# A change to a kernel

A Trainium2 kernel in raw Bass. Each change is traced through the code before it is run; then its result is given, and at the end why.

## The inputs

From the reference program:

~~~python
D_MODEL = 1024
BATCH = 1
SEQ = 1024
DEPTH = 2
DEC_BATCH = 8
DEC_SEQ = 8
PAST_LEN = 2048
PAGE_SIZE = 128
N_A_LAYERS = DEPTH // 2
N_B_LAYERS = DEPTH - N_A_LAYERS
A_HEADS = 8
A_DQK = D_MODEL // 16
A_DV = D_MODEL // A_HEADS
A_CHUNK = 64
A_F_BIAS_LO = 3.0
A_F_BIAS_HI = 6.0
B_HEADS = 8
B_D_NOPE = 128
B_D_ROPE = 64
B_D_V = 128
B_KV_RANK = D_MODEL // 4
B_Q_RANK = D_MODEL // 2
Q_BLOCK = 128
ROPE_THETA = 10000.0
ATTN_SCALE = (B_D_NOPE + B_D_ROPE) ** -0.5
N_EXPERTS = 16
N_GROUPS = 4
EXPERTS_PER_GROUP = N_EXPERTS // N_GROUPS
TOP_K = 2
D_EXPERT = D_MODEL // 2
MOE_BLOCK = 128
ALPHA = (2 * DEPTH) ** 0.25
BETA = (8 * DEPTH) ** -0.25
EPS = 1e-6
kernel_name = 'yoco_mlstm_mla_grouped_moe_decoder_step'
f32 = jnp.float32
~~~

The reference program's inputs, by name, type and shape:

~~~text
x_prompt: float32 [1, 1024, 1024]
x_sample: float32 [8, 8, 1024]
cache_latent: float32 [160, 128, 256]
cache_krope: float32 [160, 128, 64]
page_table: int32 [8, 16]
state_C: float32 [1, 8, 8, 64, 128]
state_n: float32 [1, 8, 8, 64]
state_m: float32 [1, 8, 8]
c_prompt: float32 [1, 1024]
c_sample: float32 [8, 1024]
ada_w: float32 [2, 1024, 6144]
ada_b: float32 [2, 6144]
ln_g: float32 [2, 2, 1024]
ln_b: float32 [2, 2, 1024]
a_w_in: float32 [1, 1024, 3088]
a_b_gates: float32 [1, 16]
a_norm_g: float32 [1, 1024]
a_w_out: float32 [1, 1024, 1024]
b_w_kv_a: float32 [1024, 320]
b_kv_norm_g: float32 [256]
b_w_uk: float32 [256, 8, 128]
b_w_uv: float32 [256, 8, 128]
b_w_dq: float32 [1, 1024, 512]
b_q_norm_g: float32 [1, 512]
b_w_uq: float32 [1, 512, 1536]
b_w_o: float32 [1, 1024, 1024]
router_w: float32 [1024, 16]
router_b: float32 [16]
e_w_gate: float32 [2, 16, 1024, 512]
e_w_up: float32 [2, 16, 1024, 512]
e_w_down: float32 [2, 16, 512, 1024]
~~~

## The kernel

This version passes the check below. Parts that the changes do not touch are left out, as marked.

~~~python
from contextlib import ExitStack
import math
import numpy as np
import concourse.bass as bass
from concourse import mybir
F32 = mybir.dt.float32
F32R = mybir.dt.float32r
I32 = mybir.dt.int32
ALU = mybir.AluOpType
ACT = mybir.ActivationFunctionType
AX = mybir.AxisListType.X
P = 128
D = 1024
KD = D // P
HALF = 512
SEQ = 1024
BATCHES, STEPS = 8, 8
NSAMP = BATCHES * STEPS
N = SEQ + NSAMP
PT = SEQ // P
TILES = PT + 1
# ... lines 22 to 28 left out
KVR, ROPE, QR = 256, 64, 512
# ... lines 30 to 41 left out
SCALE = float(NOPE + ROPE) ** -0.5
# ... lines 43 to 46 left out
def rows_of(t):
    return NSAMP if t is TILES - 1 else P
def load_mods(eng, g, dst, layer, which, sample, sem):
# ... lines 50 to 56 left out
def stage_front(nc, g):
# ... lines 58 to 60 left out
    with nc.cleanup_on_exit(), ExitStack() as ctx:
        def sb(n, s, d=F32):
            return ctx.enter_context(nc.sbuf_tensor(f"in_{n}", s, d))
# ... lines 64 to 66 left out
        shift, scale, h = sb("shift", [P, 2, D]), sb("scale", [P, 2, D]), sb("h", [P, D])
# ... lines 68 to 82 left out
        s_mods, s_gw, s_gh, s_gl, s_h, s_T, s_hh, s_hl, s_hi, s_lo, s_mm, s_ev, s_gm, s_ge = (sem(x) for x in (
# ... lines 84 to 131 left out
        def _(sp):
# ... lines 133 to 158 left out
            PIECES = GROUPS_AFTER * KD
            piece = 0
            for c in range(CHUNKS):
                for t in range(TILES):
                    n, slot = rows_of(t), t % 2 if t < PT else 2
                    if c == 1 and t == 0:
                        sp.wait_ge(s_h, TILES)
# ... lines 166 to 203 left out
        def upper(act, c, i, par):
            act.wait_ge(s_raw[par], 16 * (KD // 2) * c + 16 * i + 16)
            nc.scalar.copy(wh[:, c % 2, bass.ds(i * 2 + par, 1), :].rearrange("p o n -> p (o n)"), raw[:, par, :]
                           ).then_inc(s_hi, 1)
        def lower(v, c, i, par):
            v.wait_ge(s_hi, KD * c + i * 2 + par + 1)
            at = (slice(None), c % 2, bass.ds(i * 2 + par, 1), slice(None))
            nc.vector.tensor_tensor(wl[at].rearrange("p o n -> p (o n)"), raw[:, par, :],
                                    wh[at].rearrange("p o n -> p (o n)").bitcast(F32), ALU.subtract).then_inc(s_lo, 1)
        @block.vector
        def _(v):
# ... lines 215 to 222 left out
            def modulate(t, n, z):
# ... lines 224 to 230 left out
                v.sem_inc(s_h, 1)
# ... lines 232 to 417 left out
        def _(pe):
# ... lines 419 to 436 left out
            def turn(t, n):
                pe.wait_ge(s_h, t + 1)
                if t > 0:
                    pe.wait_ge(s_hl, t)
                    pe.sem_inc(s_turning, 1)
                for k in range(KD):
                    mm = T.transpose(psT[:, k, 0:n], h[0:n, k * P:(k + 1) * P], g.ident[0:n, 0:n])
                mm.then_inc(s_T, 1)
# ... lines 445 to 451 left out
            def job(c, odd, t):
                n, slot = rows_of(t), t % 2 if t < PT else 2
                pe.wait_ge(s_ev, c * TILES + t)
                product(ps[0:n, slot, :], t, n, wh[:, odd], wl[:, odd]).then_inc(s_mm, 1)
# ... lines 456 to 458 left out
            for t in range(TILES):
# ... lines 460 to 464 left out
                else:
                    product(ps[:, 0, :], 0, P, wh[:, 0], wl[:, 0]).then_inc(s_mm, 1)
                pe.wait_ge(s_ge, t + 1)
                product(psG[0:rows_of(t), t % 2, 0:GATES], t, rows_of(t), gh, gl).then_inc(s_gm, 1)
# ... lines 469 to 484 left out
            def turn_back():
# ... lines 486 to 492 left out
                T.matmul(psG[:, 1, 0:H * NC], g.ones[0:H, :], decd[:], start=True, stop=True).then_inc(s_back, 1)
# ... lines 494 to 513 left out
        def _(act):
# ... lines 515 to 519 left out
            nc.scalar.activation(ex[:], cT[:], ACT.Exp, scale=-1.0).then_inc(s_exp, 1)
            act.wait_ge(s_gw, 16)
            nc.scalar.copy(gh[:], graw[:]).then_inc(s_gh, 1)
# ... lines 523 to 525 left out
            def leave(c, t, i, slot, n):
                act.wait_ge(s_mm, TILES * c + t + 1)
# ... lines 528 to 576 left out
def stage_mlstm(nc, g):
    ORDER = (0, PT) + tuple(range(1, PT))
    LAST = len(ORDER) - 1
    S = ORDER.index(PT)
    with nc.cleanup_on_exit(), ExitStack() as ctx:
        def sb(n, s, d=F32):
            return ctx.enter_context(nc.sbuf_tensor(f"m_{n}", s, d))
# ... lines 584 to 637 left out
        def _(sp):
            def rows(i, dst, src, sems):
                t, s, sample = at(i)
# ... lines 641 to 646 left out
            def early(i):
                t, s, sample = at(i)
# ... lines 649 to 693 left out
        def _(pe):
            T = nc.tensor
            def turn(i):
                t, s, _ = at(i)
                pe.wait_ge(s_qk[s], loads(i))
                if i >= 1:
                    pe.wait_ge(s_P, i)
                for z in range(2):
                    for p in range(PAIRS):
                        mm = T.transpose(psT[:, z, p * P:(p + 1) * P],
                                         qk[:, s, z * HALF + p * P:z * HALF + (p + 1) * P], g.ident[:])
                mm.then_inc(s_T, 1)
# ... lines 706 to 744 left out
            def products(i):
                t, s, sample = at(i)
# ... lines 747 to 808 left out
        def _(po):
# ... lines 810 to 822 left out
            def queries(i):
                t, s, sample = at(i)
# ... lines 825 to 834 left out
            def causal(i):
                t, s, sample = at(i)
# ... lines 837 to 887 left out
        def _(act):
# ... lines 889 to 897 left out
            def exponentials(i):
                t, s, sample = at(i)
# ... lines 900 to 910 left out
            def by_batch():
# ... lines 912 to 914 left out
                for z in range(2):
                    A.activation(qz[:, :, z, :], qsT[:, s, :, :].rearrange("p a t -> p (a t)").rearrange(
                        "p (h k) -> p h k", h=H), ACT.Copy, scale=g.zmask[:, z:z + 1])
                    A.activation(kwz[:, :, z, :], kw[:, s, :].rearrange("p (h k) -> p h k", h=H), ACT.Copy,
                                 scale=g.zmask[:, z:z + 1])
                act.drain()
                act.sem_inc(s_byz, 1)
            def keep(i):
# ... lines 923 to 926 left out
                for b in range(2):
                    A.copy(num[:, s, b:6:2, :], psN[:, b, 0:3 * AUG].rearrange("p (h v) -> p h v", h=3))
                A.copy(num[:, s, 6:8, :], psN[:, 2, 0:2 * AUG].rearrange("p (h v) -> p h v", h=2))
                act.drain()
                act.sem_inc(s_Nc, 1)
            def keep_y(i, a):
                t, s, sample = at(i)
                act.wait_ge(s_Y, 2 * i + a + 1)
                if sample:
                    A.copy(g.mixT[:, 4 * a:4 * a + 4, SEQ:N].rearrange("p k (a b) -> p k a b", b=16),
                           psY[:].rearrange("p k (a b) -> p k a b", b=32)[:, :, :, 0:16]).then_inc(s_Yc, 1)
                else:
                    A.copy(g.mixT[:, 4 * a:4 * a + 4, t * P:(t + 1) * P], psY[:]).then_inc(s_Yc, 1)
            def decay(i):
                z = sample_part(i)
                act.wait_ge(s_N, S + 1)
                for h in range(H):
                    c = A.activation(Cs[:, z, h, :], Cs[:, z, h, :], ACT.Copy, scale=g.decayS[:, z, h:h + 1])
# ... lines 945 to 949 left out
            for i in range(LAST + 1):
# ... lines 951 to 957 left out
                if i + 1 == S:
                    act.wait_ge(s_qzt, 1)
                    for z in range(2):
                        A.copy(qzT[:, 4 * z:4 * z + 4, :], psU[:, z, :].rearrange("p (h t) -> p h t", h=4))
# ... lines 962 to 972 left out
        def _(v):
# ... lines 974 to 997 left out
            def states(i):
                t = ORDER[i]
# ... lines 1000 to 1061 left out
def stage_out_proj(nc, g, layer, weight, x_prompt, x_sample, norm=None):
    with nc.cleanup_on_exit(), ExitStack() as ctx:
        def sb(n, s, d=F32):
            return ctx.enter_context(nc.sbuf_tensor(f"o{layer}_{n}", s, d))
# ... lines 1066 to 1075 left out
        gate, scale, shift = sb("gate", [P, D]), sb("scale", [P, D]), sb("shift", [P, D])
        h2 = sb("h2", [P, 2, D])
        hT = sb("hT", [P, KD, P])
        shiftS = sb("shift_sample", [P, D])
        land = [raw[:, 0, :], raw[:, 1, :], h2[:, 0, :], h2[:, 1, :], hT[:].rearrange("p k t -> p (k t)"), z[:, :],
# ... lines 1081 to 1085 left out
        s_hi, s_lo, s_ld, s_gate, s_rw, s_ng, s_mh, s_ml, s_Y, s_read, s_var, s_sd, s_h2, s_T, s_hT, s_R, s_done = (
            sem(x) for x in ("w_upper", "w_lower", "side_loaded", "gate_loaded", "router_loaded", "norm_loaded", "mix_upper",
                             "mix_lower", "y_summed", "y_read", "variance", "deviation", "h2_ready", "h2_turned", "h2T_ready",
# ... lines 1089 to 1096 left out
        def _(sp):
# ... lines 1098 to 1111 left out
            load_mods(sp, g, scale, layer, SCALE2, False, s_ld)
# ... lines 1113 to 1120 left out
            for t in range(TILES):
                n = rows_of(t)
# ... lines 1123 to 1127 left out
        def _(pe):
            T = nc.tensor
            def project(t, ks):
                n, par = rows_of(t), t % 2
                if ks[0] == 0:
                    pe.wait_ge(s_ml, t + 1)
                    if t >= 2:
                        pe.wait_ge(s_read, t - 1)
                for k in ks:
                    if t == 0:
                        pe.wait_ge(s_lo, k + 1)
                    up, lw = mh[:, par, k, 0:n], ml[:, par, k, 0:n]
                    for c in range(2):
                        dst, cols = ps[0:n, par, c * HALF:(c + 1) * HALF], slice(c * HALF, (c + 1) * HALF)
                        T.matmul(dst, up, wh[:, k, cols], start=(k == 0), stop=False)
                        T.matmul(dst, up, wl[:, k, cols], start=False, stop=False)
                        mm = T.matmul(dst, lw, wh[:, k, cols], start=False, stop=(k == KD - 1))
                if ks[-1] == KD - 1:
                    mm.then_inc(s_Y, 1)
            def turn(t):
                n = rows_of(t)
                pe.wait_ge(s_h2, t + 1)
                if t >= 1:
                    pe.wait_ge(s_hT, t)
                for k in range(KD):
                    mm = T.transpose(psT[:, k, 0:n], h2[0:n, t % 2, k * P:(k + 1) * P], g.ident[0:n, 0:n])
                mm.then_inc(s_T, 1)
            def logits(t):
                n = rows_of(t)
                pe.wait_ge(s_hT, t + 1)
# ... lines 1158 to 1161 left out
                for k in range(KD):
                    mm = T.matmul(psR[0:n, 0:E], hT[:, k, 0:n], rw[:, k, :], start=(k == 0), stop=(k == KD - 1))
                mm.then_inc(s_R, 1)
            project(0, range(KD))
            project(1, range(KD))
            for t in range(TILES - 2):
                project(t + 2, range(KD // 2))
                turn(t)
                project(t + 2, range(KD // 2, KD))
                logits(t)
            for t in (LAST - 1, LAST):
                turn(t)
                logits(t)
        @block.scalar
        def _(act):
            S = nc.scalar
            def upper(t):
                n, par = rows_of(t), t % 2
                if t >= 2:
                    act.wait_ge(s_Y, t - 1)
                S.copy(mh[:, par, :, 0:n], g.mixT[:, :, t * P:t * P + n]).then_inc(s_mh, 1)
            def deviation(t):
                n = rows_of(t)
                act.wait_ge(s_var, t + 1)
                S.activation(sd[0:n, :], sd[0:n, :], ACT.Sqrt).then_inc(s_sd, 1)
            def copy_turned(t):
                n = rows_of(t)
                act.wait_ge(s_T, t + 1)
                for j in range(2):
                    c = S.copy(hT[:, j * 4:j * 4 + 4, 0:n], psT[:, j * 4:j * 4 + 4, 0:n])
                c.then_inc(s_hT, 1)
            def logits_out(t):
                n = rows_of(t)
                act.wait_ge(s_R, t + 1)
                S.copy(g.logits[0:n, t, :], psR[0:n, 0:E]).then_inc(s_done, 1)
            upper(0)
            if norm is not None:
                act.wait_ge(s_ng, 16)
            for k in range(KD):
                act.wait_ge(s_w[k], 16)
                if norm is not None:
                    S.activation(wh[:, k, :], land[k], ACT.Copy, scale=ng[:, k:k + 1]).then_inc(s_hi, 1)
                else:
                    S.copy(wh[:, k, :], land[k]).then_inc(s_hi, 1)
            upper(1)
            for t in range(TILES):
                if t >= 2:
                    logits_out(t - 2)
                if t + 2 < TILES:
                    upper(t + 2)
                deviation(t)
# ... lines 1213 to 1218 left out
        def _(v):
            V = nc.vector
            V.memset(g.logits[:], 0.0)
            def lower(t):
                n, par = rows_of(t), t % 2
                v.wait_ge(s_mh, t + 1)
                V.tensor_tensor(ml[:, par, :, 0:n], g.mixT[:, :, t * P:t * P + n], mh[:, par, :, 0:n].bitcast(F32),
                                ALU.subtract).then_inc(s_ml, 1)
            def normalise(t):
                n, par = rows_of(t), t % 2
# ... lines 1229 to 1231 left out
                if t + 2 < TILES:
                    lower(t + 2)
# ... lines 1234 to 1249 left out
            def finish_x(t):
                n = rows_of(t)
# ... lines 1252 to 1255 left out
            def h2_of(t, source, factor, add, plus):
                n, o = rows_of(t), h2[0:rows_of(t), t % 2, :]
# ... lines 1258 to 1263 left out
            lower(0)
# ... lines 1265 to 1271 left out
            lower(1)
            v.wait_ge(s_gate, 16)
            for t in range(PT):
# ... lines 1275 to 1278 left out
                h2_of(t, g.x[:, t, :], scale, shift, 1.0)
# ... lines 1280 to 1292 left out
def stage_experts(nc, g, layer):
    with nc.cleanup_on_exit(), ExitStack() as ctx:
        def sb(n, s, d=F32):
            return ctx.enter_context(nc.sbuf_tensor(f"e{layer}_{n}", s, d))
# ... lines 1297 to 1299 left out
        PIECES = 4
# ... lines 1301 to 1413 left out
        def _(pe):
            T = nc.tensor
            def turn_x(b):
                pe.wait_ge(s_x, 16 * b + 16)
                for k in range(KD):
                    mm = T.transpose(psX[:, k, :], xg[:, k * P:(k + 1) * P], g.ident[:])
                mm.then_inc(s_xt, 1)
            def piece(out, upper, lower, z, c, n, w):
                for i in range(n):
                    k = c * n + i
                    cols = w(k)
                    T.matmul(out, upper[:, k, :], wh[:, z, cols], start=k == 0, stop=False)
                    T.matmul(out, upper[:, k, :], wl[:, z, cols], start=False, stop=False)
                    mm = T.matmul(out, lower[:, k, :], wh[:, z, cols], start=False, stop=k == PIECES * n - 1)
# ... lines 1428 to 1445 left out
            def turn_hidden(b):
                pe.wait_ge(s_hid, b + 2)
                for f in range(FT):
                    mm = T.transpose(psH[:, f, :], hid[:, f * P:(f + 1) * P], g.ident[:])
# ... lines 1450 to 1472 left out
            T.matmul(psY[:, 1, 0:TILES * E], g.ones[:], b2, start=True, stop=True).then_inc(s_cnt, 1)
# ... lines 1474 to 1489 left out
        def _(act):
            S = nc.scalar
            def upper(z, b, pieces=range(PIECES)):
                act.wait_ge(s_raw[z], b * 16 + 16)
                for c in pieces:
                    S.copy(wh[:, z, c * PC:(c + 1) * PC], raw[:, z, c * PC:(c + 1) * PC]).then_inc(s_hi[z], 1)
            def renew(z, b, fresh, used, pieces=range(PIECES)):
                with act.If(fresh > 0):
                    act.wait_ge(s_used[z], used)
                    upper(z, b, pieces)
# ... lines 1500 to 1502 left out
            def copy_x(half):
                S.copy(xh[:, half * 4:half * 4 + 4, :], psX[:, half * 4:half * 4 + 4, :]).then_inc(s_xh, 1)
# ... lines 1505 to 1507 left out
            def copy_hidden(b):
                act.wait_ge(s_ht, b + 1)
                S.copy(hh[:], psH[:]).then_inc(s_hh, 1)
            def store(b):
                act.wait_ge(s_used[DOWN], b + 2)
                act.wait_ge(s_st, 16 * b + 32)
                for z in range(2):
                    S.copy(y[:, z * HALF:(z + 1) * HALF], psY[:, z, :])
# ... lines 1516 to 1539 left out
            S.activation(sc[:], g.logits[:], ACT.Exp, scale=-1.0).then_inc(s_e, 1)
            upper(GATE, 0)
            upper(UP, 0)
# ... lines 1543 to 1568 left out
        def _(v):
            V = nc.vector
            def lower(z, b, pieces=range(PIECES)):
                for c in pieces:
                    v.wait_ge(s_hi[z], b * PIECES + PIECES + c + 1)
                    at = slice(c * PC, (c + 1) * PC)
                    V.tensor_tensor(wl[:, z, at], raw[:, z, at], wh[:, z, at].bitcast(F32), ALU.subtract
                                    ).then_inc(s_lo[z], 1)
            def renew(z, b, fresh, pieces=range(PIECES)):
                with v.If(fresh > 0):
                    lower(z, b, pieces)
# ... lines 1580 to 1756 left out
            lower(GATE, 0)
            lower_x(0, 0)
            lower_x(0, 1)
            lower(UP, 0)
# ... lines 1761 to 1765 left out
def stage_combine(nc, g, layer, last):
    with nc.cleanup_on_exit(), ExitStack() as ctx:
        def sb(n, s, d=F32):
            return ctx.enter_context(nc.sbuf_tensor(f"c{layer}_{n}", s, d))
# ... lines 1770 to 1776 left out
        s_ld, s_mods, s_first, s_both, s_gated, s_var, s_sd, s_off, s_norm, s_x, s_st = (sem(x) for x in (
            "side_loaded", "mods_loaded", "first_weighted", "both_summed", "gated", "variance", "deviation",
# ... lines 1779 to 1797 left out
        def _(po):
            def gather(t):
                n, par = rows_of(t), t % 2
# ... lines 1801 to 1807 left out
            for t in range(TILES):
                n = rows_of(t)
                po.wait_ge(s_both, t + 1)
                z = zr[0:n, t % RING, :]
                nc.gpsimd.tensor_tensor(z, z, gate[0:n, t // PT, :], ALU.mult).then_inc(s_gated, 1)
# ... lines 1813 to 1815 left out
        def _(act):
            def first(t):
                n, par = rows_of(t), t % 2
# ... lines 1819 to 1821 left out
                nc.scalar.activation(zr[0:n, t % RING, :], ya[0:n, par, :], ACT.Copy,
                                     scale=g.weight[0:n, 0, t:t + 1]).then_inc(s_first, 1)
            first(0)
            first(1)
            for t in range(TILES):
                n, par = rows_of(t), t % 2
# ... lines 1828 to 1830 left out
                nc.scalar.activation(sd[0:n, par:par + 1], sd[0:n, par:par + 1], ACT.Sqrt).then_inc(s_sd, 1)
                act.wait_ge(s_off, t + 1)
                z = zr[0:n, t % RING, :]
                nc.scalar.activation(z, z, ACT.Identity, bias=off[0:n, par:par + 1], scale=sd[0:n, par:par + 1]
                                     ).then_inc(s_norm, 1)
        @block.vector
        def _(v):
            V = nc.vector
            v.wait_ge(s_ld, 32)
            def both(t):
                n, z = rows_of(t), zr[0:rows_of(t), t % RING, :]
# ... lines 1842 to 1844 left out
            def finish(t):
                n, z = rows_of(t), zr[0:rows_of(t), t % RING, :]
# ... lines 1847 to 1851 left out
            for t in range(TILES):
                n, par, z = rows_of(t), t % 2, zr[0:rows_of(t), t % RING, :]
                if t + 1 < TILES:
                    both(t + 1)
                v.wait_ge(s_gated, t + 1)
# ... lines 1857 to 1870 left out
                V.tensor_scalar(off[0:n, par:par + 1], mv[0:n, 0:1], s, -1.0, ALU.mult, ALU.mult).then_inc(s_off, 1)
            finish(TILES - 1)
# ... lines 1873 to 1880 stand in the diff
            return ctx.enter_context(nc.sbuf_tensor(f"l_{n}", s, d))
        def sem(n):
# ... lines 1883 to 1894 left out
        wdq = y[:].rearrange("p a b d -> p (a b d)").rearrange("p (k n) -> p k n", k=KD)
        lg, lb, gate = sb("lg", [P, D]), sb("lb", [P, D]), sb("gate", [P, D])
        x_sample = gate[0:NSAMP, :]
        scale, shift = sb("scale", [P, D]), sb("shift", [P, D])
        gateS = shift
        hT = shift[:, 0:KD * NSAMP].rearrange("p (k t) -> p k t", k=KD)
# ... lines 1901 to 1903 left out
        junk = sb("squares", [P, QR])
        rows, feat, gain = sb("rows", [4 * KD, P]), sb("features", [P, 4, KD]), sb("gain", [P, KD])
        both_rows, ones = sb("bias_rows", [33, KVA + QR], F32R), sb("ones33", [33, P], F32R)
# ... lines 1907 to 1911 left out
        psQ = ctx.enter_context(nc.psum_tensor("l_psQ", [P, 2, HALF], F32))
# ... lines 1913 to 1918 left out
        s_gate, s_gateS, s_ln, s_mods, s_side, s_wdq = (sem(x) for x in (
            "gate_loaded", "gate_sample_loaded", "norm_loaded", "mods_loaded", "side_loaded", "wdq_loaded"))
        s_first, s_gated, s_mid, s_var, s_dev, s_off, s_zn, s_h = (sem(x) for x in (
            "first_weighted", "gated", "y_used", "variance", "deviation", "offset_ready", "normalised_x",
            "h_ready"))
        s_g = [sem("rows_gathered0"), sem("rows_gathered1")]
        s_T, s_xh, s_xl, s_mm, s_ss, s_ms, s_root, s_nrm, s_post, s_out, s_cql, s_hT, s_hTc = (sem(x) for x in (
            "turned", "x_upper", "x_lower", "projected", "squares_summed", "mean_squares", "roots", "normalised",
            "latents_turned", "latents_out", "cq_lower", "h_turned", "h_copied"))
# ... lines 1928 to 1935 stand in the diff
                                     g.mods[0:1, (6 + SHIFT1) * D:(7 + SHIFT1) * D])):
                sp.dma_start(rows[j * KD:(j + 1) * KD, :], src.rearrange("o (k p) -> (o k) p", p=P)).then_inc(s_v, 16)
# ... lines 1938 to 1943 left out
            load_mods(sp, g, gateS, 0, GATE2, True, s_gateS)
            load_mods(sp, g, scale, 1, SCALE1, True, s_mods)
# ... lines 1946 to 1964 stand in the diff
                if i >= 1:
                    keep(i - 1)
# ... lines 1967 to 1975 left out
            sp.wait_ge(s_kept[0], 16 * (PT // 2 + 1))
            sp.wait_ge(s_kept[1], 16 * (PT // 2))
# ... lines 1978 to 1984 stand in the diff
                                                 ).then_inc(s_g[i % 2], 16)
            gather(0)
# ... lines 1987 to 1991 left out
        def _(pe):
            T = nc.tensor
            pe.wait_ge(s_v, 64)
            T.transpose(psC[:, 0, 0:4 * KD], rows[:], g.ident[0:4 * KD, 0:4 * KD]).then_inc(s_vT, 1)
            pe.wait_ge(s_vec, 1)
            for k in range(KD):
                pe.wait_ge(s_raw[k], 32)
                T.matmul(flatL[0:33, 0:KVA], bias[:, k, 0, :], raw[:, k, 0:KVA], start=(k == 0), stop=(k == KD - 1))
# ... lines 2000 to 2006 stand in the diff
                for k in range(4 * z, 4 * z + 4):
# ... lines 2008 to 2019 stand in the diff
                    for dst, hi, lo in ((psK[0:n, par, 0:KVA], whk, wlk), (psQ[0:n, par, :], whq, wlq)):
                        if sample and hi is whq:
                            continue
                        T.matmul(dst, xh[:, k, 0:n], hi[:, k, :], start=(k == 0), stop=False)
                        T.matmul(dst, xh[:, k, 0:n], lo[:, k, :], start=False, stop=False)
                        T.matmul(dst, xl[:, k, 0:n], hi[:, k, :], start=False, stop=False)
                if z == 1:
                    pe.wait_ge(s_blow, 1)
                    mm = T.matmul(psK[0:n, par, 0:KVA], ones[:, 0:n], both_rows[:, 0:KVA], start=False, stop=True)
                    if not sample:
# ... lines 2030 to 2036 stand in the diff
                    pe.wait_ge(s_cql, i)
                for k in range(4):
                    T.transpose(psC[:, k, 0:n], cq[0:n, k * P:(k + 1) * P], g.ident[0:n, 0:n])
                for k in range(2):
                    T.transpose(psL[:, k, 0:n], lat[0:n, par, k * P:(k + 1) * P], g.ident[0:n, 0:n])
                T.transpose(psL[:, 2, 0:n], kr[0:n, par, :, :].rearrange("p a r -> p (a r)"),
# ... lines 2043 to 2065 stand in the diff
            S = nc.scalar
# ... lines 2067 to 2072 stand in the diff
                S.activation(whk[:, k, :], raw[:, k, 0:KVA], ACT.Copy, scale=feat[:, 0, k:k + 1])
                S.activation(whq[:, k, :], raw[:, k, KVA:], ACT.Copy, scale=gain[:, k:k + 1])
# ... lines 2075 to 2100 stand in the diff
                S.activation(junk[0:n, :], psQ[0:n, par, :], ACT.Square, accum_out=ss[0:n, 1:2])
                act.drain()
                act.sem_inc(s_ss, 1)
                act.wait_ge(s_ms, i + 1)
                S.activation(rs[0:n, :], rs[0:n, :], ACT.Sqrt)
# ... lines 2106 to 2112 stand in the diff
                    S.copy(g.cqS[:], psC[:, :, 0:n])
                S.copy(g.latT[:, :, t * P:t * P + n], psL[:, 0:2, 0:n])
# ... lines 2115 to 2143 stand in the diff
                    first(i + 3)
                if i + 1 < TILES:
                    copy_turned(i + 1, 0)
                if i >= 1:
                    back(i - 1)
                if i + 2 < TILES:
                    deviation(i + 2)
                if i + 1 < TILES:
# ... lines 2152 to 2160 stand in the diff
        def _(v):
            V = nc.vector
            V.memset(bias[:], 0.0)
# ... lines 2164 to 2177 left out
            def lower(k):
                v.wait_ge(s_up, k + 1)
                V.scalar_tensor_tensor(out=wlk[:, k, :], in0=raw[:, k, 0:KVA], scalar=feat[:, 0, k:k + 1],
                                       in1=whk[:, k, :].bitcast(F32), op0=ALU.mult, op1=ALU.subtract)
                V.scalar_tensor_tensor(out=wlq[:, k, :], in0=raw[:, k, KVA:], scalar=gain[:, k:k + 1],
                                       in1=whq[:, k, :].bitcast(F32), op0=ALU.mult, op1=ALU.subtract)
# ... lines 2184 to 2190 stand in the diff
                                       op0=ALU.mult, op1=ALU.add)
                v.drain()
                if t == PT:
                    v.wait_ge(s_gateS, 16 * BATCHES)
                else:
                    v.wait_ge(s_gate, 16)
# ... lines 2197 to 2203 stand in the diff
                v.sem_inc(s_mid, 1)
                for a in range(2):
                    V.bn_stats(stats[0:n, a, :], z[:, a * HALF:(a + 1) * HALF])
                v.drain()
                V.bn_aggr(mv[0:n, par, :], stats[0:n, :, :].rearrange("p a s -> p (a s)"))
# ... lines 2209 to 2228 stand in the diff
                v.drain()
                v.wait_ge(s_mods, 32 * BATCHES)
                V.scalar_tensor_tensor(out=scale[0:n, :], in0=scale[0:n, :], scalar=1.0, in1=x_sample,
                                       op0=ALU.add, op1=ALU.mult)
# ... lines 2233 to 2239 stand in the diff
                v.drain()
                v.sem_inc(s_ms, 1)
                if i >= 2:
# ... lines 2243 to 2258 left out
                V.scalar_tensor_tensor(out=cq[0:n, :], in0=psQ[0:n, par, :], scalar=rs[0:n, 1:2], in1=gq[0:n, :],
                                       op0=ALU.mult, op1=ALU.mult)
# ... lines 2261 to 2267 stand in the diff
            lower(0)
# ... lines 2269 to 2284 stand in the diff
            v.drain()
            v.sem_inc(s_blow, 1)
            v.wait_ge(s_side, 48)
            for i in range(TILES):
                if i + 2 < TILES:
# ... lines 2290 to 2296 stand in the diff
                if i + 2 < TILES:
                    middle(i + 2)
# ... lines 2299 to 2306 left out
def stage_attend(nc, g):
# ... lines 2308 to 2310 left out
    ORDER = (4, 0, 7, None, 6, 1, None, 2, 5, 3)
    with nc.cleanup_on_exit(), ExitStack() as ctx:
        def sb(n, s, d=F32):
            return ctx.enter_context(nc.sbuf_tensor(f"a_{n}", s, d))
# ... lines 2315 to 2341 left out
        s_c, s_w, s_wh, s_wl, s_job, s_ja, s_jv, s_swap, s_qr, s_S, s_max, s_exp, s_nrm, s_T, s_pT, s_o, s_oa, s_ov = (
# ... lines 2343 to 2359 left out
        def tiles(par2):
            units = 0
            for t, i in enumerate(ORDER):
# ... lines 2363 to 2372 left out
        PROMPT_BEFORE = [sum(i is not None for i in ORDER[:t]) for t in range(TILE_COUNT + 1)]
        SAMPLE_BEFORE = [sum(i is None for i in ORDER[:t]) for t in range(TILE_COUNT + 1)]
# ... lines 2375 to 2413 left out
        def _(po):
# ... lines 2415 to 2424 left out
            def at(u):
                z, t = divmod(u, TILES)
                return slice(t * P, t * P + rows_of(t)), slice(z * HALF, (z + 1) * HALF)
# ... lines 2428 to 2430 left out
            def load_x(u):
                if u >= 2:
                    po.wait_ge(s_xo[u % 2], 16 * (u // 2))
                po.dma_start(xh[0:rows_of(u % TILES), u % 2, :], g.x_kept[at(u)]).then_inc(s_xi[u % 2], 16)
            def finish_x(u):
                part = xh[0:rows_of(u % TILES), u % 2, :]
# ... lines 2437 to 2439 left out
                n = rows_of(u % TILES)
# ... lines 2441 to 2465 left out
        def _(pe):
# ... lines 2467 to 2520 left out
            def head(pair, par2, more=True):
                h = pair * 2 + par2
                kind = list(tiles(par2))
                def scores(t, i, c):
# ... lines 2525 to 2527 left out
                    elif t == 2:
                        pe.wait_ge(s_ja, 6 * h + 6)
                    elif t % 2:
# ... lines 2531 to 2534 left out
                    if i is None:
# ... lines 2536 to 2542 left out
                        if c == 3:
# ... lines 2544 to 2547 left out
                            for z in range(2):
                                mm = T.matmul(psS[rows(z), at + 1, 0:STEPS], g.ident[0:NQ, 0:NQ], g.smask[0:NQ, :],
# ... lines 2550 to 2559 left out
                def turn(t, i, c):
                    pe.wait_ge(s_nrm, h * TILE_COUNT + t + 1)
                    pe.wait_ge(s_pT, h * TILE_COUNT + t + 1)
                    for j in range(4 if i is None else i + 1):
                        mm = T.transpose(psP[:, j, :], pb[:, t % 2, j * P:(j + 1) * P], g.ident[:])
                    if c == 3:
                        mm = T.transpose(psP[0:STEPS, 4, :], pb[:, t % 2, HALF:HALF + STEPS], g.ident[:])
                    mm.then_inc(s_T, 1)
# ... lines 2568 to 2595 left out
                for t in range(TILE_COUNT):
                    if t + 2 < TILE_COUNT:
                        scores(*kind[t + 2])
                    turn(*kind[t])
# ... lines 2600 to 2620 left out
            for c in range(2):
                for q in range(PAIR):
                    mm = T.transpose(psP[:, c * PAIR + q, :], oQ[:, q, c * P:(c + 1) * P], g.ident[:])
# ... lines 2624 to 2635 left out
        def _(act):
# ... lines 2637 to 2643 left out
            def split(h):
                act.wait_ge(s_w, 48 * h + 48)
                S.copy(wqh[:], wq[:]).then_inc(s_wh, 1)
            def queries(h, par2, r):
                act.wait_ge(s_job, JOBS * h + 2 * r + 1)
                S.copy(qn[:, r * HALF:(r + 1) * HALF], psS[:, 2 * par2, :]).then_inc(s_ja, 1)
            def swap_halves(h, r):
                act.wait_ge(s_jv, 2 * h + r + 1)
                for a in range(2):
                    S.copy(swap[64 * a:64 * a + 64, :], prod[64 - 64 * a:128 - 64 * a, :])
                act.drain()
                act.sem_inc(s_swap, 1)
            def keys(h, par2):
                for c in range(2):
                    act.wait_ge(s_job, JOBS * h + 5 + c)
                    S.copy(kT[:, c * HALF:(c + 1) * HALF], psS[:, 2 * par2 + c, :]).then_inc(s_ja, 1)
            def head(pair, par2, more=True):
                h = pair * 2 + par2
                kind = list(tiles(par2))
                def exp(t, i, c):
                    par, (at, parts) = t % 2, banks(par2, t)
                    act.wait_ge(s_max, h * TILE_COUNT + t + 1)
                    if i is None:
                        if c >= 1:
                            S.activation(alpha[:, c % 2:c % 2 + 1], dS[:], ACT.Exp)
                        S.activation(pb[:, par, 0:HALF], psS[:, at, :], ACT.Exp, bias=nm[:, par:par + 1],
                                     scale=SCALE, accum_out=rsum[:, par:par + 1])
                        if c == 3:
                            S.activation(pb[:, par, HALF:HALF + STEPS], psS[:, at + 1, 0:STEPS], ACT.Exp,
                                         bias=nm[:, par:par + 1], scale=SCALE, accum_out=rs8[:])
                    else:
                        at, parts, w = halves(par2, t, i)
                        S.activation(pb[:, par, 0:parts * w].rearrange("p (a w) -> p a w", a=parts),
                                     psS[:, at:at + parts, 0:w], ACT.Exp, bias=nm[:, par:par + 1], scale=SCALE,
# ... lines 2678 to 2680 left out
                def copy_turned(t, i, c):
                    par, n = t % 2, 4 if i is None else i + 1
                    act.wait_ge(s_T, h * TILE_COUNT + t + 1)
                    for lo in range(0, n, 4):
                        hi = min(n, lo + 4)
                        S.copy(pT[:, par, lo:hi, :], psP[:, lo:hi, :])
                    if c == 3:
                        S.copy(pT[0:STEPS, par, 4, :], psP[0:STEPS, 4, :])
                    act.drain()
                    act.sem_inc(s_pT, 1)
                def output(t, i, c):
                    if i is not None:
                        act.wait_ge(s_o, h * TILE_COUNT + t + 1)
                        S.copy(g.mixT[:, bass.ds(h, 1), i * P:(i + 1) * P].rearrange("p o t -> p (o t)"),
                               psO[:, 0:P]).then_inc(s_oa, 1)
                for c in range(2):
                    act.wait_ge(s_job, JOBS * h + 7 + c)
                    S.copy(vv[:, c * 4:c * 4 + 4, :], psS[:, 2 * (1 - par2) + c, :].rearrange("p (j v) -> p j v", j=4)
# ... lines 2699 to 2721 left out
            S.copy(qnS[:].rearrange("p h t -> p (h t)"), psP[:, 0:4, :].rearrange("p a t -> p (a t)")).then_inc(s_pn, 1)
# ... lines 2723 to 2725 left out
            for c in range(2):
                S.copy(g.qS[:, c, :, :, :].rearrange("p b h t -> p h b t"),
# ... lines 2728 to 2739 left out
            S.copy(oS[:, 0, :, :], psP[:, 0:PAIR, :]).then_inc(s_oSa, 1)
            act.wait_ge(s_fin, 1)
            S.copy(g.mixT[:, :, SEQ:N], psO[:].rearrange("p (h t) -> p h t", h=H))
        @block.vector
        def _(v):
            V = nc.vector
            def lower(h):
                v.wait_ge(s_wh, h + 1)
                V.tensor_tensor(wql[:], wq[:], wqh[:].bitcast(F32), ALU.subtract).then_inc(s_wl, 1)
# ... lines 2749 to 2756 left out
            def head(pair, par2, more=True):
                h = pair * 2 + par2
                kind = list(tiles(par2))
# ... lines 2760 to 2790 left out
                def normalise(t, i, c):
# ... lines 2792 to 2808 left out
                    v.sem_inc(s_nrm, 1)
# ... lines 2810 to 2828 left out
                for t in range(TILE_COUNT):
# ... lines 2830 to 2834 left out
                    if more:
                        if t == 3:
                            lower(h + 1)
# ... lines 2838 to 2844 left out
            lower(0)
# ... lines 2846 to 2912 left out
def constants():
# ... lines 2914 to 2916 left out
    o["ident"] = np.eye(P)
# ... lines 2918 to 2941 left out
RESIDENT = ("ident", "tri", "lmask", "qmask", "smask", "zmask", "count_down", "count_up", "steps")
def stage_constants(nc, g):
    with nc.cleanup_on_exit(), ExitStack() as ctx:
        s, s_one = nc.alloc_semaphore("constants"), nc.alloc_semaphore("ones")
# ... lines 2946 to 2955 left out
        def _(v):
            nc.vector.memset(g.ones[:], 1.0)
# ... lines 2958 to 2960 left out
def build(nc, ins, const, outs, stages=99):
# ... lines 2962 to 3000 left out
    with ctx:
        def dram(n, s, d=F32):
            return nc.dram_tensor(n, s, d, kind="Internal").ap()
        def sb(n, s, d=F32):
            return ctx.enter_context(nc.sbuf_tensor(n, s, d))
# ... lines 3006 to 3015 left out
        g.ones = sb("ones", [P, P])
        g.resident = {}
        for k in RESIDENT:
            shape, _ = CONST_SHAPES[k]
            g.resident[k] = sb(f"c_{k}", list(shape))
        g.ident = g.resident["ident"]
# ... lines 3022 to 3029 left out
        g.s_x = ctx.enter_context(nc.semaphore("x_loaded"))
# ... lines 3031 to 3037 left out
        with ExitStack() as gated:
            def gsb(n, s):
                return gated.enter_context(nc.sbuf_tensor(n, s, F32))
# ... lines 3041 to 3057 left out
        with nc.sbuf_tensor("mixT1", [P, KD, N], F32) as g.mixT:
            with ExitStack() as attending:
                def asb(n, s):
                    return attending.enter_context(nc.sbuf_tensor(n, s, F32))
# ... lines 3062 to 3065 left out
                g.s_first = [attending.enter_context(nc.semaphore(f"first_weights{h}")) for h in range(H)]
# ... lines 3067 to 3079 left out
def kernel(**inputs):
# ... lines 3081 to 3089 left out
    outs = {k: nc.dram_tensor(f"out_{k}", list(s), F32, kind="ExternalOutput").ap() for k, s in OUTPUTS.items()}
# ... lines 3091 to 3105 left out
~~~

## The check

Each version is built for the chip and then run in the instruction-level simulator with its race detector on. The run must end, and the outputs must be finite and agree with the reference within bounds. A version can fail by a data race, a semaphore race, a deadlock, NaN or inf, wrong values, a read of memory that it has not written, or a refusal by the build. The simulator fills memory that was never written with NaN and refuses most reads of bytes that still belong to an earlier tile. The race detector takes semaphore waits and drains, with what follows from them, as order. Queue order serves between TensorE's matmuls and transposes, except in the row-tile case below; on another engine it does not order a compute instruction's write after an earlier compute instruction's read, whatever the distance. It also counts as data races, when nothing orders them, two engines on one PSUM bank and 32-partition quadrant, reads included; two matmuls from different row tiles of one tiling mode into one bank and quadrant; and two Pool instructions in which different Q7 cores both read or both write the same 16 partitions, the cores being counted from each operand's start partition. A wait on an engine's compute instruction covers its earlier compute instructions. Most reads of SBUF or PSUM bytes last written under another tensor's name are refused, padding included.

## Change 1, to the kernel above

~~~diff
--- before.py
+++ after.py
@@ -1873,8 +1873,6 @@
 def stage_combine_latents(nc, g):
     KVA = KVR + ROPE
     half = ROPE // 2
-    ORDER = list(range(PT - 1)) + [PT, PT - 1]
-    SAMPLE_AT = ORDER.index(PT)
     LAST = TILES - 1
     with nc.cleanup_on_exit(), ExitStack() as ctx:
         def sb(n, s, d=F32):
@@ -1928,8 +1926,6 @@
         s_st = [sem("rows_stored0"), sem("rows_stored1")]
         s_kept = [sem("x_kept0"), sem("x_kept1")]
         block = ctx.enter_context(nc.Block())
-        def size(i):
-            return rows_of(ORDER[i])
         @block.sync
         def _(sp):
             for j, src in enumerate((g.ln_g[1:2, :], g.ln_b[1:2, :], g.mods[0:1, (6 + SCALE1) * D:(7 + SCALE1) * D],
@@ -1946,19 +1942,19 @@
             sp.dma_start(lg[0:NSAMP, :], g.ln_g[1:2, :].broadcast_to([NSAMP, D])).then_inc(s_ln, 16)
             sp.dma_start(lb[0:NSAMP, :], g.ln_b[1:2, :].broadcast_to([NSAMP, D])).then_inc(s_ln, 16)
             def keep(i):
-                t, n = ORDER[i], size(i)
+                t, n = i, rows_of(i)
                 sp.wait_ge(s_zn, i + 1)
                 sp.dma_start(g.x_kept[t * P:t * P + n, :], g.x[0:n, t, :]).then_inc(s_kept[i % 2], 16)
             def store(i):
-                t, n, par = ORDER[i], size(i), i % 2
+                t, n, par = i, rows_of(i), i % 2
                 sp.wait_ge(s_nrm, i + 1)
                 sp.dma_start(g.lat[t * P:t * P + n, :], lat[0:n, par, :]).then_inc(s_st[par], 16)
                 sp.dma_start(g.krope[t * P:t * P + n, :], kr[0:n, par, 0, :]).then_inc(s_st[par], 16)
             for i in range(TILES):
                 if i >= 1:
                     store(i - 1)
-                if i == SAMPLE_AT - 1:
-                    sp.wait_ge(s_gated, SAMPLE_AT + 1)
+                if i == PT - 2:
+                    sp.wait_ge(s_gated, TILES)
                     load_mods(sp, g, shift, 1, SHIFT1, True, s_mods)
                     sp.wait_ge(s_mid, TILES)
                     sp.dma_start(wdq, g.w_dq.rearrange("(k p) n -> p k n", p=P)).then_inc(s_wdq, 16)
@@ -1978,7 +1974,7 @@
         @block.gpsimd
         def _(po):
             def gather(i):
-                t, n = ORDER[i], size(i)
+                t, n = i, rows_of(i)
                 for k in range(2):
                     nc.gpsimd.indirect_dma_start(y[0:n, i % 2, k, :], None, g.yrows,
                                                  bass.IndirectOffsetOnAxis(g.dest[0:n, k, t:t + 1], axis=0)
@@ -2000,7 +1996,7 @@
                 mm = T.matmul(flatC[0:33, :], bias[:, k, 1, :], raw[:, k, KVA:], start=(k == 0), stop=(k == KD - 1))
             mm.then_inc(s_bsum, 1)
             def turn(i, z):
-                t, n = ORDER[i], size(i)
+                t, n = i, rows_of(i)
                 pe.wait_ge(s_zn, i + 1)
                 if i >= 1:
                     pe.wait_ge(s_xl, 2 * (i - 1) + z + 1)
@@ -2008,12 +2004,14 @@
                     mm = T.transpose(psT[:, k, 0:n], g.x[0:n, t, k * P:(k + 1) * P], g.ident[0:n, 0:n])
                 mm.then_inc(s_T, 1)
             def project(i, z):
-                n, par, sample = size(i), i % 2, ORDER[i] == PT
+                n, par, sample = rows_of(i), i % 2, i == PT
                 pe.wait_ge(s_xl, 2 * i + z + 1)
                 if z == 0 and i >= 2:
                     pe.wait_ge(s_nrm, i - 1)
                 for k in range(4 * z, 4 * z + 4):
-                    if k == 6 and i >= 1:
+                    if k == 6 and i == 0:
+                        turn(1, 0)
+                    elif k == 6 and not sample:
                         turn_latents(i - 1)
                     if i == 0:
                         pe.wait_ge(s_low, k + 1)
@@ -2030,7 +2028,7 @@
                         mm = T.matmul(psQ[0:n, par, :], ones[:, 0:n], both_rows[:, KVA:], start=False, stop=True)
                         mm.then_inc(s_mm, 1)
             def turn_latents(i):
-                n, par = size(i), i % 2
+                n, par = rows_of(i), i % 2
                 pe.wait_ge(s_nrm, i + 1)
                 if i >= 1:
                     pe.wait_ge(s_out, i)
@@ -2043,23 +2041,27 @@
                             g.ident[0:n, 0:n]).then_inc(s_post, 1)
             turn(0, 0)
             turn(0, 1)
-            for i in range(TILES):
-                sample, par = ORDER[i] == PT, i % 2
+            for i in range(PT):
                 for z in range(2):
                     project(i, z)
-                    if i + 1 < TILES:
+                    if i >= 1 or z == 1:
                         turn(i + 1, z)
-                if sample:
-                    pe.wait_ge(s_h, 1)
-                    for k in range(KD):
-                        mm = T.transpose(psQ[:, par, k * NSAMP:(k + 1) * NSAMP], scale[0:NSAMP, k * P:(k + 1) * P],
-                                         g.ident[0:NSAMP, 0:NSAMP])
-                    mm.then_inc(s_hT, 1)
-                    pe.wait_ge(s_hTc, 1)
-                    pe.wait_ge(s_wdq, 16)
-                    for k in range(KD):
-                        mm = T.matmul(psQ[0:NSAMP, par, :], hT[:, k, :], wdq[:, k, :], start=(k == 0), stop=(k == KD - 1))
-                    mm.then_inc(s_mm, 1)
+            par = PT % 2
+            pe.wait_ge(s_nrm, PT - 1)
+            pe.wait_ge(s_h, 1)
+            for k in range(KD):
+                mm = T.transpose(psQ[:, par, k * NSAMP:(k + 1) * NSAMP], scale[0:NSAMP, k * P:(k + 1) * P],
+                                 g.ident[0:NSAMP, 0:NSAMP])
+            mm.then_inc(s_hT, 1)
+            project(PT, 0)
+            project(PT, 1)
+            pe.wait_ge(s_hTc, 1)
+            pe.wait_ge(s_wdq, 16)
+            for k in range(KD):
+                if k == 4:
+                    turn_latents(PT - 1)
+                mm = T.matmul(psQ[0:NSAMP, par, :], hT[:, k, :], wdq[:, k, :], start=(k == 0), stop=(k == KD - 1))
+            mm.then_inc(s_mm, 1)
             turn_latents(LAST)
         @block.scalar
         def _(act):
@@ -2067,6 +2069,7 @@
             for k in range(KD):
                 act.dma_start(raw[:, k, 0:KVA], g.w_kv_a[k * P:(k + 1) * P, :]).then_inc(s_raw[k], 16)
             S.copy(ones[:], g.ones[0:33, :])
+            S.activation(junk[:, 0:1], g.ones[:, 0:1], ACT.Sqrt)
             def upper(k):
                 act.wait_ge(s_vec, 1)
                 act.wait_ge(s_raw[k], 32)
@@ -2075,26 +2078,26 @@
                 act.drain()
                 act.sem_inc(s_up, 1)
             def first(i):
-                t, n = ORDER[i], size(i)
+                t, n = i, rows_of(i)
                 act.wait_ge(s_g[i % 2], 32 * (i // 2) + 32)
                 S.activation(y[0:n, i % 2, 0, :], y[0:n, i % 2, 0, :], ACT.Copy,
                              scale=g.weight[0:n, 0, t:t + 1]).then_inc(s_first, 1)
             def deviation(i):
-                n, par = size(i), i % 2
+                n, par = rows_of(i), i % 2
                 act.wait_ge(s_var, i + 1)
                 S.activation(sd[0:n, par:par + 1], sd[0:n, par:par + 1], ACT.Sqrt).then_inc(s_dev, 1)
             def normalise_x(i):
-                t, n, par = ORDER[i], size(i), i % 2
+                t, n, par = i, rows_of(i), i % 2
                 act.wait_ge(s_off, i + 1)
                 z = g.x[0:n, t, :]
                 S.activation(z, z, ACT.Identity, bias=off[0:n, par:par + 1], scale=sd[0:n, par:par + 1]
                              ).then_inc(s_zn, 1)
             def copy_turned(i, z):
-                n = size(i)
+                n = rows_of(i)
                 act.wait_ge(s_T, 2 * i + z + 1)
                 S.copy(xh[:, 4 * z:4 * z + 4, 0:n], psT[:, 4 * z:4 * z + 4, 0:n]).then_inc(s_xh, 1)
             def squares(i):
-                n, par = size(i), i % 2
+                n, par = rows_of(i), i % 2
                 act.wait_ge(s_mm, i + 1)
                 S.activation(junk[0:n, 0:KVR], psK[0:n, par, 0:KVR], ACT.Square, accum_out=ss[0:n, 0:1])
                 act.drain()
@@ -2106,7 +2109,7 @@
                 act.drain()
                 act.sem_inc(s_root, 1)
             def back(i):
-                t, n = ORDER[i], size(i)
+                t, n = i, rows_of(i)
                 act.wait_ge(s_post, i + 1)
                 S.copy(g.cqh[:, :, t * P:t * P + n], psC[:, :, 0:n])
                 if t == PT:
@@ -2115,29 +2118,32 @@
                 S.copy(g.krT[:, t * P:t * P + n], psL[:, 2, 0:n])
                 act.drain()
                 act.sem_inc(s_out, 1)
-            upper(0)
-            upper(1)
+            for k in range(2):
+                upper(k)
             first(0)
-            upper(2)
-            upper(3)
+            for k in range(2, 4):
+                upper(k)
             first(1)
-            upper(4)
-            upper(5)
+            for k in range(4, 6):
+                upper(k)
             deviation(0)
             normalise_x(0)
-            upper(6)
-            upper(7)
             copy_turned(0, 0)
             copy_turned(0, 1)
-            deviation(1)
-            normalise_x(1)
+            for k in range(6, KD):
+                upper(k)
             first(2)
             act.wait_ge(s_bsum, 1)
             S.copy(both_rows[:, 0:KVA], flatL[0:33, 0:KVA])
             S.copy(both_rows[:, KVA:], flatC[0:33, :])
             act.drain()
             act.sem_inc(s_bup, 1)
+            deviation(1)
+            normalise_x(1)
             for i in range(TILES):
+                if i == PT:
+                    act.wait_ge(s_hT, 1)
+                    S.copy(hT, psQ[:, i % 2, :].rearrange("p (k t) -> p k t", k=KD)).then_inc(s_hTc, 1)
                 if i >= 1:
                     squares(i - 1)
                 if i + 3 < TILES:
@@ -2152,9 +2158,6 @@
                     copy_turned(i + 1, 1)
                 if i + 2 < TILES:
                     normalise_x(i + 2)
-                if ORDER[i] == PT:
-                    act.wait_ge(s_hT, 1)
-                    S.copy(hT, psQ[:, i % 2, :].rearrange("p (k t) -> p k t", k=KD)).then_inc(s_hTc, 1)
             squares(LAST)
             back(LAST)
         @block.vector
@@ -2184,7 +2187,7 @@
                 v.drain()
                 v.sem_inc(s_low, 1)
             def gated(i):
-                t, n = ORDER[i], size(i)
+                t, n = i, rows_of(i)
                 z = y[0:n, i % 2, 0, :]
                 v.wait_ge(s_first, i + 1)
                 V.scalar_tensor_tensor(out=z, in0=y[0:n, i % 2, 1, :], scalar=g.weight[0:n, 1, t:t + 1], in1=z,
@@ -2197,7 +2200,7 @@
                 V.tensor_tensor(z, z, (gateS if t == PT else gate)[0:n, :], ALU.mult).then_inc(s_gated, 1)
                 v.drain()
             def middle(i):
-                t, n, par = ORDER[i], size(i), i % 2
+                t, n, par = i, rows_of(i), i % 2
                 z = g.x[0:n, t, :]
                 V.scalar_tensor_tensor(out=z, in0=z, scalar=ALPHA, in1=y[0:n, par, 0, :], op0=ALU.mult, op1=ALU.add)
                 v.drain()
@@ -2209,20 +2212,21 @@
                 v.drain()
                 V.tensor_scalar(sd[0:n, par:par + 1], mv[0:n, par, 1:2], EPS, None, ALU.add).then_inc(s_var, 1)
             def offset(i):
-                n, par = size(i), i % 2
+                n, par = rows_of(i), i % 2
                 d = sd[0:n, par:par + 1]
                 v.wait_ge(s_dev, i + 1)
                 V.reciprocal(d, d)
                 v.drain()
                 V.tensor_scalar(off[0:n, par:par + 1], mv[0:n, par, 0:1], d, -1.0, ALU.mult, ALU.mult).then_inc(s_off, 1)
             def lower_x(i, z):
-                n = size(i)
+                n = rows_of(i)
                 v.wait_ge(s_xh, 2 * i + z + 1)
                 V.tensor_tensor(xl[:, 4 * z:4 * z + 4, 0:n], psT[:, 4 * z:4 * z + 4, 0:n],
                                 xh[:, 4 * z:4 * z + 4, 0:n].bitcast(F32), ALU.subtract).then_inc(s_xl, 1)
             def sample_h():
-                n, i = NSAMP, SAMPLE_AT
+                n = NSAMP
                 v.wait_ge(s_ln, 32)
+                v.wait_ge(s_zn, TILES)
                 V.tensor_tensor(x_sample, g.x[0:n, PT, :], lg[0:n, :], ALU.mult)
                 v.drain()
                 V.tensor_tensor(x_sample, x_sample, lb[0:n, :], ALU.add)
@@ -2233,7 +2237,7 @@
                 v.drain()
                 V.tensor_tensor(scale[0:n, :], scale[0:n, :], shift[0:n, :], ALU.add).then_inc(s_h, 1)
             def normalise(i):
-                t, n, par = ORDER[i], size(i), i % 2
+                t, n, par = i, rows_of(i), i % 2
                 v.wait_ge(s_ss, i + 1)
                 V.tensor_scalar(rs[0:n, 0:1], ss[0:n, 0:1], 1.0 / KVR, EPS, ALU.mult, ALU.add)
                 V.tensor_scalar(rs[0:n, 1:2], ss[0:n, 1:2], 1.0 / QR, EPS, ALU.mult, ALU.add)
@@ -2261,7 +2265,7 @@
                 v.drain()
                 v.sem_inc(s_nrm, 1)
             def lower_cq(i):
-                t, n = ORDER[i], size(i)
+                t, n = i, rows_of(i)
                 v.wait_ge(s_out, i + 1)
                 V.tensor_tensor(g.cql[:, :, t * P:t * P + n], psC[:, :, 0:n],
                                 g.cqh[:, :, t * P:t * P + n].bitcast(F32), ALU.subtract).then_inc(s_cql, 1)
@@ -2269,16 +2273,18 @@
             lower(1)
             gated(0)
             middle(0)
+            lower(2)
             offset(0)
-            lower(2)
             lower(3)
             gated(1)
-            for k in range(4, KD):
-                lower(k)
             lower_x(0, 0)
             lower_x(0, 1)
+            lower(4)
+            lower(5)
             middle(1)
+            lower(6)
             offset(1)
+            lower(7)
             v.wait_ge(s_bup, 1)
             for ps, cols, w in ((flatL, slice(0, KVA), KVA), (flatC, slice(KVA, KVA + QR), QR)):
                 V.tensor_tensor(both_rows[32:33, cols], ps[32:33, 0:w], both_rows[32:33, cols].bitcast(F32), ALU.subtract)
@@ -2290,7 +2296,7 @@
                     gated(i + 2)
                 if i >= 1:
                     normalise(i - 1)
-                if ORDER[i] == PT:
+                if i == PT - 1:
                     sample_h()
                 if i + 1 < TILES:
                     lower_x(i + 1, 0)
~~~

### Trace

**Step 1. Hunks in order.** Constants are PT=8, TILES=9, LAST=8.
- `ORDER`, `SAMPLE_AT` and `size` go. The old order was 0..6, 8, 7; the new one is 0..8, so the sample tile (64 rows) has i=8, par 0.
- SP: keep and store by i. The mods and `wdq` block sits at i==6 and waits for `s_gated` 9.
- Pool: gather by i.
- PE: `turn(1,0)` moves into `project(0,1)` at k==6. The loop covers 0..7. A tail does the sample transposes into psQ bank 0, then `project(8,*)`, then the `wdq` product with `turn_latents(7)` at k==4.
- ACT: an early `Sqrt` into `junk`, a reordered prologue, and the `hT` copy at the head of i==8.
- DVE: `sample_h` at i==7 with a new wait `s_zn` 9, and a reordered prologue.

**Step 2. Names.** Does a printed line still use `ORDER`, `size` or `SAMPLE_AT` in this stage? Every printed use is replaced. `sample_h` drops `i`, and all its lines are printed without it. Lines 1967–1975, 2243–2258 and 2299–2306 are left out; nothing is claimed about their text.

**Step 3. Prologue, deadlock.** ACT runs upper 0,1, first(0), upper 2,3, first(1), upper 4,5, deviation(0), normalise_x(0), copy_turned(0,0), copy_turned(0,1), upper 6,7, first(2), bias copies, deviation(1), normalise_x(1). DVE runs lower 0,1, gated(0), middle(0), lower 2, offset(0), lower 3, gated(1), lower_x(0,*), lower 4,5, middle(1), lower 6, offset(1), lower 7, then the wait on `s_bup`.
- deviation(0) needs `s_var` 1 from middle(0), which needs only first(0) and two uppers.
- offset(0) follows lower 2 (`s_up` 3, already issued) and `s_dev` 1. This closes.
- copy_turned(0,0) needs `s_T` 1. PE's turn(0,0) needs `s_zn` 1 and the bias sums before it, which need DMAs and `s_vec`.
- lower_x(0,*) needs those copies. lower 4,5 need `s_up` 5 and 6, issued before the copies. middle(1) then gives `s_var` 2.
- deviation(1) comes after `act.wait_ge(s_bsum, 1)`, and the bias sums precede turn(0,0) on PE. lower 6 needs upper 6, which is before deviation(1). offset(1) then frees normalise_x(1).

No cycle appears.

**Step 4. turn(1,0) inside project(0,1).** It waits for `s_zn` 2 (normalise_x(1), shown reachable without project(0,1)) and `s_xl` 1. Does it overwrite psT data still being read? It writes k=0..3, the first bank; lower_x(0,0), which followed copy_turned(0,0), has read that half, as `s_xl` 1 shows. copy_turned(1,0) then overwrites xh 0..3 after `s_T` 3; project(0,0) stands earlier on PE, and project(0,1) reads only k=4..7. turn(1,1) comes after project(0,1), so xh 4..7 is equally safe. `s_T` still counts turns in order: 3 for (1,0), 4 for (1,1). The open sums are in psK and psQ, so transposes into psT leave their written bits alone.

**Step 5. Engine-local hazards in the prologue.** lower and gated end with `v.drain()`. `stats` and `mv` from middle(0) are read before its last drain or before lower's drain. middle(2) rewrites sd column 0, which normalise_x(0) reads on ACT: DVE has meanwhile waited on `s_xh` from copy_turned(1,0), issued after normalise_x(0). A wait on an engine's compute instruction covers its earlier compute instructions, so this is ordered. The same holds for column 1 at middle(3).

**Step 6. The early Sqrt.** `junk[:, 0:1]` is written from `g.ones[:, 0:1]`, set by memset in stage_constants. It is a legal one-column activation without a new bias operand. `junk` is next written by squares, after many `act.drain()` in upper. No other printed engine uses it. The ScalarE page on activation tables in the Trainium skill explains the motive: a first use of a set costs a table load.

**Step 7. Middle trip, i=3.** PE: project(3,0), turn(4,0), project(3,1) with turn_latents(2) at k==6, turn(4,1). turn_latents(2) needs `s_nrm` 3, from DVE's i=3 normalise(2), which needs squares(2) at ACT's i=3 and `s_mm` 3. `s_xl` 8 for project(3,1) came from DVE's i=2. For i=1, turn_latents(0) is reached by `elif k == 6 and not sample`. No latents are skipped: 0..6 here, 7 in the `wdq` loop, 8 at the end.

**Step 8. sample_h.** At DVE i=7 it waits for `s_zn` 9. ACT does normalise_x(8) at i=6, after deviation(8), which needs middle(8) from DVE i=6. offset(8) lies in unseen lines, but ACT's printed pairing and the prologue's offset(0), offset(1) place it with i=6. `s_mods` 256 needs SP at i==6: store(5) needs `s_nrm` 6 (DVE i=6), then `s_gated` 9 by gated(8) in DVE i=6. gated(8) is now the last reader of gateS=shift, so 9 is the right count before the shift load. `x_sample` lies in gate, last read by gated(7); gated drains, so the write is ordered.

**Step 9. wdq.** It covers all of `y`. SP waits for `s_mid` 9, raised after drains; middle(8) is the last reader and all gathers fed tiles 0 to 8. This closes on `sp.wait_ge(s_mid, TILES)`.

**Step 10. PE tail against ACT.** The tail waits for `s_nrm` 7, so tile 6, psQ bank 0's last user, is read out by squares(6) and normalise(6). It waits for `s_h` 1. ACT at i=8 waits for `s_hT` before squares(7): can this cycle? `s_hT` needs turn(8,1), turn_latents(6), `s_nrm` 7 and sample_h; these need ACT only up to i=7 (squares(6), copies of tile 8, back(6)). DVE reaches sample_h after normalise(6), without squares(7). It closes. The copy writes `hT` over shift: DVE's last shift read precedes `s_h`, then `s_hT`. ACT reads bank 0 while PE writes psK, another bank; the `wdq` product waits for `s_hTc`.

**Step 11. Last counts.** project(8,*) waits for `s_xl` 17 and 18 from DVE i=7, and its psK slot 0 is free by `s_nrm` 7. It skips psQ, so `s_mm` 9 comes only from the `wdq` product, which covers psK too. turn_latents(7) mid-sum needs `s_nrm` 8: squares(7) follows the hT copy on ACT, and normalise(7) is DVE i=8. It writes psC and psL only. back(7) gets `s_post` 8, then turn_latents(8) needs `s_out` 8. `s_kept` ends at 5×16 and 4×16, as SP expects.

**Step 12. Weighing.** The riskiest new access is the sample's reuse of psQ bank 0 ahead of project(8), closed by `pe.wait_ge(s_nrm, PT - 1)`. The `hT` overwrite is closed by `s_h` then `s_hT`. No fault was found in printed lines, and the remaining doubt rests in unseen lines. The forecast is a pass.

Verdict before the run: it passes the check (chance of passing: 88 in 100).

### Result

The version passed the check. It also gave the right result on a Trainium2 chip.

## Why change 1 passed

A near version failed with a data race:

~~~text
RaceCondition: Single-core race (core 0)
WRITE(l_x_upper) without proper synchronization with prior op READ(l_x_upper) which is PE instruction #5191, but this WRITE is only synchronized with PE instructions through #5186.
Prior Instruction I-8360 :  PE Matmult out=[dt.float32@l_psQ_set:[[1024, 128], [1, 512]]] in=[dt.float32r@l_wq_lower_8076_set+3072:[[4096, 128], [1, 512]], dt.float32r@l_x_upper_set+768:[[1024, 128], [1, 128]]] start_tensor_calc=False stop_tensor_calc=False tile_size=(128, 128) tile_position=(0, 0) 
[cut]
~~~

From that version to this one:

~~~diff
--- before.py
+++ after.py
@@ -2012,5 +2012,4 @@
                     if k == 6 and i == 0:
                         turn(1, 0)
-                        turn(1, 1)
                     elif k == 6 and not sample:
                         turn_latents(i - 1)
@@ -2046,5 +2045,5 @@
                 for z in range(2):
                     project(i, z)
-                    if i >= 1:
+                    if i >= 1 or z == 1:
                         turn(i + 1, z)
             par = PT % 2
~~~

The easiest place to break is the early turn of tile 1 inside `project(0, 1)`. `turn(1, 0)` refills the first half of psT; ACT's `copy_turned(1, 0)` then overwrites xh 0..3. That is safe at k == 6, because `project(0, 0)`, the only reader of tile 0's xh 0..3 on PE (DVE's `lower_x(0, 0)` is covered by the turn's wait for `s_xl` 1), stands earlier there and `act.wait_ge(s_T, 2 * i + z + 1)` covers it.

The second half has no such cover until k = 7 is done. The condition `if i >= 1 or z == 1:` puts `turn(1, 1)` after `project(0, 1)`, so the increment that releases `copy_turned(1, 1)` follows every matmul that reads xh 4..7.

The near version issued `turn(1, 1)` beside `turn(1, 0)` at k == 6. Its message shows a WRITE of `l_x_upper` synchronized with PE only through #5186, while PE #5191 reads it at offset 768 with a `wq_lower` operand at 3072. With rows of 1024 and 128 columns per k, 768 is k = 6: the matmul of `xh` with `lo` for psQ, issued after the turn. The writer is likely `copy_turned(1, 1)`. The rule is the message's: a wait on PE covers only instructions up to the one that increments.

The trace in hindsight. The forecast was right, and step 4 decided it: "turn(1,1) comes after project(0,1), so xh 4..7 is equally safe" names the order that the near version lacked. Its numbers hold: `s_xl` 1, `s_T` 3 and 4. Recounted too: `s_gated` 9, `s_xl` 17 and 18, `s_nrm` 7 and 8, `s_kept` 5×16 and 4×16, `s_mods` 256. Step 8 places offset(8) by inference from left-out lines, as it says; the call of normalise(7) that step 11 uses is printed, as `normalise(i - 1)` at i = 8, with only part of its body left out. The pass settles for the checker the doubts left on unseen lines; the chip run gave the right result as well.

To carry over. When a PE step that releases another engine's overwrite is moved into the middle of a matmul loop, check which later matmuls of that loop still read the buffer: the semaphore covers only PE instructions up to its increment.
